# A change to a kernel

A Trainium2 kernel in raw Bass. Each change is traced through the code before it is run; then its result is given, and at the end why.

## The inputs

From the reference program:

~~~python
D_MODEL = 1024
BATCH = 1
SEQ = 256
DEPTH = 1
GRID_W = 64
CTX_LEN = 256
EPS = 1e-6
N_MOD = 6
SGU_WIDTH = 1024
SGU_CHUNK = 128
SGU_GROUPS = 8
SGU_GROUP_DIM = SGU_WIDTH // SGU_GROUPS
GLA_HEADS = 4
GLA_KEY_DIM = D_MODEL // 2
GLA_VAL_DIM = D_MODEL
GLA_HEAD_K = GLA_KEY_DIM // GLA_HEADS
GLA_HEAD_V = GLA_VAL_DIM // GLA_HEADS
GLA_RANK = 16
GLA_GATE_NORMALIZER = 16.0
GLA_CHUNK = 64
D_FF = 2816
CONV_K = 3
IN_SPLITS = (SGU_WIDTH, SGU_WIDTH, GLA_KEY_DIM, GLA_VAL_DIM, D_MODEL, D_MODEL, GLA_KEY_DIM, GLA_VAL_DIM, 2 * GLA_RANK)
D_IN = sum(IN_SPLITS)
OFF_KVG = sum(IN_SPLITS[:6])
DEPTH_2 = 2
N_MIXERS = 2
N_META = 16
GDN_HEADS = 8
GDN_HEAD_DIM = 128
GDN_WIDTH = GDN_HEADS * GDN_HEAD_DIM
GDN_CONV = 4
CHUNK = 64
META_PAD = (-N_META) % CHUNK
SC_WIDTH = D_MODEL
SC_CONV = 3
FFN_CONV = 3
N_LAYERS_A = (DEPTH_2 + 1) // 2
N_LAYERS_B = DEPTH_2 // 2
ALPHA = (2.0 * DEPTH_2) ** 0.25
BETA_INIT = (8.0 * DEPTH_2) ** -0.25
LN_EPS = 1e-5
RMS_EPS = 1e-6
L2_EPS = 1e-6
def setup_inputs(seed=0):
    out = dict(first_inputs(seed))
    for name, value in second_inputs(seed + 1).items():
        if name != "x":
            out[name + "_2"] = value
    return out
def setup_inputs(seed=0):
    import zlib
    import numpy as np
    out = dict(_drawn_inputs(seed))
    spreads = {}
    factors = {'c_ctx': 3.712,
     'b_ada': 4.296,
     'sgu_ln_g': 7.745,
     'sgu_ln_b': 64.0,
     'sgu_b': 3.903,
     'gla_b2': 8.0,
     'gla_norm_g': 4.202,
     'ffn_conv_b': 8.0,
     'a_norm_2': 22.965}
    for name, (base, spread) in spreads.items():
        noise = np.random.default_rng([zlib.crc32(name.encode()), seed]).standard_normal(out[name].shape)
        drawn = base * np.exp(spread * noise) if base else spread * noise
        out[name] = __import__('jax').numpy.asarray(drawn.astype(out[name].dtype))
    for name, factor in factors.items():
        out[name] = (out[name] * factor).astype(out[name].dtype)
    return out
~~~

## The kernel

This version passes the check below. Parts that the changes do not touch are left out, as marked.

~~~python
from contextlib import ExitStack
import numpy as np
import concourse.bass as bass
from concourse import mybir
F32 = mybir.dt.float32
F32R = mybir.dt.float32r
I32 = mybir.dt.int32
ALU = mybir.AluOpType
ACT = mybir.ActivationFunctionType
ds = bass.ds
P = 128
D = 1024
# ... lines 13 to 56 left out
def bass_two_blocks(nc, a, out):
    ctx = ExitStack()
    with ctx:
# ... lines 60 to 224 left out
        hi_ready, lo_ready, unit_used, banks_free = sems("hi_ready lo_ready unit_used banks_free")
# ... lines 226 to 304 left out
        def in_halves(i, p):
            return i == 0 and 4 <= p < KF - 2
# ... lines 307 to 503 left out
        def _(pe):
# ... lines 505 to 561 left out
            def up(i, n, ops, split, conv0=0, val0=0, norm=None):
# ... lines 563 to 583 left out
                def pair_of_tiles(pair, p, early=False):
# ... lines 585 to 589 left out
                    step = tile_in_halves if in_halves(i, p) else tile
# ... lines 591 to 1285 left out
        def _(act):
# ... lines 1287 to 1293 left out
            def round_unit(u, s):
                act.wait_ge(landed[s], u * 4 + 16 - 4 * s)
                fn(w_hi[:, s], w_raw[:, s], ACT.Copy).then_inc(hi_ready, 1)
            def lin(name, evac, its=None, after=None):
                u0 = UNIT0[name]
                with act.Fori(*(its or (0, TILES_OF[name] // 4))) as it:
                    for s in range(SLOTS):
# ... lines 1301 to 1303 left out
                        round_unit(it * 4 + (u0 + s + 4), s)
                        if after is not None:
                            after(it * 4 + s)
            def down(i, after, its=(0, 2)):
                u0 = UNIT0[f"down{i}"]
                with act.Fori(*its) as it:
                    for j in range(4):
                        for b in range(3):
                            n = 3 * j + b
                            act.wait_ge(unit_used, it * 12 + (u0 + n + 1))
                            round_unit(it * 12 + (u0 + n + 4), n % SLOTS)
                        if after is not None:
                            after(it * 4 + j)
            def down_end(i, after):
                u0 = UNIT0[f"down{i}"]
                for n in range(12, 24):
                    act.wait_ge(unit_used, u0 + n + 1)
                    if u0 + n + 4 < UNITS:
                        round_unit(u0 + n + 4, n % SLOTS)
# ... lines 1323 to 1371 left out
            round_unit(0, 0)
            mod_rows(2)
            round_unit(1, 1)
            modulated(1)
            round_unit(2, 2)
            mod_rows(3)
            round_unit(3, 3)
# ... lines 1379 to 1386 left out
            def units(name, evac, a_, b_):
                u0 = UNIT0[name]
                for u in range(a_, b_):
                    act.wait_ge(unit_used, u0 + u + 1)
                    evac(u, u % SLOTS)
                    round_unit(u0 + u + 4, u % SLOTS)
# ... lines 1393 to 1485 left out
            act.wait_ge(vs_var, 2)
            for n in range(2):
                fn(mv[:, n, 2:3], mv[:, n, 1:2], ACT.Sqrt, bias=eps6[:, 0:1]).then_inc(vs_std, 1)
            nc.scalar.preload_act_table(ACT.Gelu)
            units("w_u", evac_u, 0, 1)
            keys(1, (2, 3))
            units("w_u", evac_u, 1, 4)
            context_state(1)
            units("w_u", evac_u, 4, 8)
            nc.scalar.preload_act_table(ACT.Silu)
            units("w_r", evac_r, 0, 8)
            nc.scalar.preload_act_table(ACT.Sigmoid)
            act.wait_ge(sgu_done, 4)
            for b in range(4):
                act.wait_ge(o_done, b + 1)
                fn(osq[:].rearrange("p h v t -> p (h v) t")[:, b::4], banks[4 + b][:, :].rearrange("p (k t) -> p k t", k=2),
                   ACT.Square).then_inc(osq_ready, 1)
            split(S_GU, half1[0], gu, gated, 0)
            lin("w_ga", lambda t, s: fn(ga[:, ds(t, 1)], banks[s][:, 0:N1].unsqueeze(1), ACT.Sigmoid).then_inc(banks_free, 1))
            for b in range(2):
                act.wait_ge(oms_done, b + 1)
                fn(orstd[:, 2 * b:2 * b + 2], banks[b][:, :].rearrange("p (h t) -> p h t", h=2), ACT.Sqrt,
                   bias=eps6[:, 0:1]).then_inc(ostd_ready, 1)
                act.wait_ge(ostd_ready, b + 1)
                act.sem_inc(banks_free, 3 if b else 1)
            nc.scalar.preload_act_table(ACT.Sigmoid)
            lin("w_gb", lambda t, s: fn(gb[:, ds(t, 1)], banks[s][:, 0:N1].unsqueeze(1), ACT.Sigmoid).then_inc(banks_free, 1))
            for k in range(KD):
                act.wait_ge(ob_ready, k % 4 + 1)
                if k >= 4:
                    act.wait_ge(split_ready, 8 * S_O + k - 3)
                fn(half0[0][:, k], pair_bank(k), ACT.Copy, scale=column("gla_norm_g", k)).then_inc(split_hi, 1)
            lin("w_br_a", None)
            def round_merged(t):
                act.wait_ge(merged, t + 1)
                fn(half1[0][:, t], pair_bank(t), ACT.Copy).then_inc(split_hi, 1)
            u0 = UNIT0["w_br_b"]
            for t in range(KD):
                act.wait_ge(unit_used, u0 + t + 1)
                if t:
                    round_merged(t - 1)
                if t == KD - 1:
                    round_merged(t)
                round_unit(u0 + t + 4, t % SLOTS)
            nc.scalar.preload_act_table(ACT.Sqrt)
            fn(n_hi[:, :, N1:], mod[:, 0, 24:32].unsqueeze(2).broadcast_to([P, KD, 2]), ACT.Copy)
            u0, t0 = UNIT0["w_o"], TILE0["w_o"]
            for t in range(KD):
                act.wait_ge(unit_used, u0 + t + 1)
                round_unit(u0 + t + 4, t % SLOTS)
                act.wait_ge(banks_free, t0 + t + 5)
                fn(sq[:, t, 0:N1], new_x(t), ACT.Square).then_inc(sq_ready, 1)
                fn(x[:, t], new_x(t), ACT.Copy)
                fn(n_hi[:, t, 0:N1], new_x(t), ACT.Copy, scale=gain[:, 2, t:t + 1]).then_inc(split_hi, 1)
            root(RMS_F, N1, 0)
            act.wait_ge(unit_used, UNIT0["up0"] + 1)
            round_unit(UNIT0["up0"] + 4, 0)
            for k in range(KD):
                act.wait_ge(normed, k + 1)
                fn(half1[0][:, k], normed_in(k), ACT.Identity, bias=mod[:, 0, 24 + k:25 + k]).then_inc(split_hi, 1)
                if k == 2:
                    act.wait_ge(unit_used, UNIT0["up0"] + 2)
                    round_unit(UNIT0["up0"] + 5, 1)
            act.wait_ge(unit_used, UNIT0["up0"] + 3)
            round_unit(UNIT0["up0"] + 6, 2)
            def ffn(i, n, f, w_center, bias, first=0):
                u0, j0 = UNIT0[f"up{i}"], KF * i
                nc.scalar.preload_act_table(f)
                def centre(pair, p):
                    if p:
                        act.wait_ge(unit_used, pair * 2 + (u0 + 1))
                    else:
                        act.wait_ge(conv_scaled, 2)
                    if p >= 4:
                        act.wait_ge(act_done, pair + (j0 - 3))
                    if in_halves(i, p):
                        fn(half_sum[:, 0], banks[banks_of(p)[0]][:, N1:], ACT.Copy).then_inc(half_copied, 1)
                        round_unit(pair * 2 + (u0 + 4), 2 * (p % 2))
                        act.wait_ge(half_added, pair * 2 - 7)
                    kw = {"scale": pv[:, ds(pair + w_center, 1)]}
# ... lines 1566 to 1572 stand in the diff
                    fn(g_hi[:, ds(pair, 1), first:n], banks[banks_of(p)[1]][:, first:n].unsqueeze(1), ACT.Copy).then_inc(g_rounded, 1)
                def value(pair, p):
                    act.wait_ge(unit_used, pair * 2 + (u0 + 2))
                    if in_halves(i, p):
                        fn(half_sum[:, 1], banks[banks_of(p)[1]][:, N1:], ACT.Copy).then_inc(half_copied, 1)
                    round_unit(pair * 2 + (u0 + 5), 2 * (p % 2) + 1)
                def activate(pair, p):
                    act.wait_ge(conv_seq, convolved(i, pair) if p < KF - 1 else TAPS0[i] + TAPS[i] * KF)
                    fn(gbuf[:, p % 2, first:n], cbuf[:, p % 4, first:n], f).then_inc(act_done, 1)
                def step(pair, p):
                    centre(pair, p)
                    if p >= 2:
# ... lines 1585 to 1590 stand in the diff
                pairs(act, 4, KF, step)
                round_g(KF - 2, KF - 2)
                activate(KF - 1, KF - 1)
                round_g(KF - 1, KF - 1)
            ffn(0, N1, ACT.Gelu, PV["conv1_w"] + 4 * KF, PV["conv1_b"])
            nc.scalar.preload_act_table(ACT.Sqrt)
            down(0, square_after("down0"))
            root(RMS_END, N1, 0)
            act.wait_ge(gdn_in, 112)
            fn(wba_hi[:], wba[:], ACT.Copy).then_inc(wba_rounded, 1)
            act.wait_ge(stage_in, 80)
            split(S_H, whole2[0], h, normed, 8)
            u0, t0 = UNIT0["a_in"], TILE0["a_in"]
            def region(p):
                return ((kr, qr, vr)[p // HN])[:, p % HN]
            def tap3(p):
                act.wait_ge(unit_used, u0 + p + 1)
                if p == 16:
                    act.wait_ge(stage_done, DONE["hq"])
                w = PV["a_conv"] + 3 * 24 + A_ORDER[p]
                fn(region(p), banks[p % SLOTS][:, 0:N2], ACT.Copy, scale=pv[:, w:w + 1]).then_inc(conv_evac, 1)
            def gate(p):
                act.wait_ge(unit_used, u0 + p + 1)
                if p == 24:
                    act.wait_ge(stage_done, DONE["kt0"])
                    act.wait_ge(banks_free, t0 + 23 + 5)
                fn(sz[:, p - 24, Z0:], banks[p % SLOTS][:, Z0:N2], ACT.Silu).then_inc(banks_free, 1)
            def rounded(p):
                act.wait_ge(unit_used, u0 + p + 1)
                round_unit(u0 + p + 4, p % SLOTS)
            def activated(p):
                act.wait_ge(banks_free, t0 + p + 5)
                fn(region(p), region(p), ACT.Silu).then_inc(conv4_act, 1)
            def squared(p):
                act.wait_ge(conv4_act, p + 1)
                if p == HN:
                    act.wait_ge(stage_done, DONE["hk"])
                fn(ksq[:, p % HN], region(p), ACT.Square).then_inc(ksq_ready, 1)
            def prefill(c):
                cn = CHUNKS[c][1]
                fn(cb[c]["uu"][0:cn], ident[0:cn, 0:cn].unsqueeze(1).broadcast_to([cn, HN, cn]), ACT.Copy) \
                    .then_inc(uu_filled, 1)
            def decay(c, n):
                cn = CHUNKS[c][1]
                act.wait_ge(dd_ready, n)
                fn(cb[c]["dd"][0:cn], cb[c]["dd"][0:cn], ACT.Exp).then_inc(dd_exp, 1)
            def product_out(c, n):
                cn = CHUNKS[c][1]
                for i, ((heads, src), b) in enumerate(zip(heads_in(f"kk{c}", cn, cn), BANKS[f"kk{c}"])):
                    act.wait_ge(mt_scaled, n + i)
                    fn(cb[c]["mt"][0:cn, heads], src, ACT.Copy).then_inc(mt_ready, 1)
                    act.wait_ge(mt_ready, n + i)
                    act.sem_inc(taken[b], 1)
            def out_half(name, dst, cols, rows, i=0, ready=None, **kw):
                act.wait_ge(stage_done, DONE[name])
                b = BANKS[name][i]
                heads, src = heads_in(name, cols, rows)[i]
                ins = fn(dst[0:rows, heads], src, ACT.Copy, **kw)
                ins.then_inc(taken[b], 1)
                if ready is not None:
                    act.wait_ge(taken[b], TURN[name, b] + 1)
                    act.sem_inc(ready, 1)
            def flipped(name, c, dst):
                cn = CHUNKS[c][1]
                out_half(name, cb[c][dst], cn, cn)
            nc.scalar.preload_act_table_set("natural_log_exp_and_others")
            tap3(0)
            act.wait_ge(gdn_in, 112)
            act.wait_ge(stage_done, DONE["ba"])
            fn(tok[:, 0], banks[5][32:32 + HN, 0:N2], ACT.Copy)
            link(fn(tok[:, 5], banks[5][0:HN, 0:N2], ACT.Abs, bias=hb[:, 1:2]))
            act.sem_inc(abs_ready, 1)
            link(fn(tok[:, 5], tok[:, 5], ACT.Exp, scale=-1.0))
            fn(hb[:, 2:3], hb[:, 0:1], ACT.Exp)
            fn(tok[:, 5], tok[:, 5], ACT.Ln, bias=1.0).then_inc(log1p_ready, 1)
            rounded(0)
            tap3(1)
            rounded(1)
            for lv in range(1, LOG2P):
                b = 4 if lv <= 4 else 7
# ... lines 1671 to 1867 left out
            def before_norm(i, name, units, split, late, shifts=None):
                j, u0, tk = i - LN0, UNIT0[name], slice(LN_FROM[i - LN0], N2)
                saved = [0]
                def rounds(t, first, last):
                    for u in range(u0 + units * t + first, u0 + units * t + last):
                        act.wait_ge(unit_used, u + 1)
                        round_unit(u + 4, u % SLOTS)
# ... lines 1875 to 1927 left out
            def ffn_normed(i, norm, conv0, val0, w_center):
                u0, j0, q0 = UNIT0[f"up{i}"], KF * i, scaled_before(i)
                def columns(pair, p):
# ... lines 1931 to 1934 left out
                    round_unit(pair * 2 + (u0 + 4), 2 * (p % 2))
# ... lines 1936 to 1945 left out
                def value(pair, p):
                    act.wait_ge(unit_used, pair * 2 + (u0 + 2))
                    fn(cols[:, p % 4, 2:4], banks[banks_of(p)[1]][:, N2:N2W], ACT.Copy).then_inc(cols_ready, 1)
                    round_unit(pair * 2 + (u0 + 5), 2 * (p % 2) + 1)
# ... lines 1950 to 1996 left out
            def cx_columns(p, half):
# ... lines 1998 to 2000 left out
                round_unit(u + 4, u % SLOTS)
# ... lines 2002 to 2014 left out
            for t in range(KD):
                act.wait_ge(unit_used, u0 + t + 1)
                fn(cols[:, t % 4, 0:2], banks[t % SLOTS][:, N2:N2W], ACT.Copy).then_inc(cols_ready, 1)
                round_unit(u0 + t + 4, t % SLOTS)
# ... lines 2019 to 2027 left out
            for u in range(u0, u0 + 12):
                act.wait_ge(unit_used, u + 1)
                round_unit(u + 4, u % SLOTS)
# ... lines 2031 to 2042 left out
        def _(dve):
# ... lines 2044 to 2385 left out
            def ffn(i, n, taps, first=0):
# ... lines 2387 to 2405 left out
                def step(pair, p):
                    seq = first_half(i, pair - 1)
                    if in_halves(i, p):
# ... lines 2409 to 2425 left out
                    if in_halves(i, p):
# ... lines 2427 to 3163 left out
~~~

## The check

Each version is built for the chip and then run in the instruction-level simulator with its race detector on. The run must end, and the outputs must be finite and agree with the reference within bounds. A version can fail by a data race, a semaphore race, a deadlock, NaN or inf, wrong values, a read of memory that it has not written, or a refusal by the build. The simulator fills memory that was never written with NaN and refuses most reads of bytes that still belong to an earlier tile.

## Change 1, to the kernel above

~~~diff
--- before.py
+++ after.py
@@ -1566,7 +1566,7 @@
                     if bias is not None:
                         kw["bias"] = pv[:, ds(pair + bias, 1)]
                     fn(cbuf[:, p % 4, first:n], banks[banks_of(p)[0]][:, first:n], ACT.Identity, **kw).then_inc(centre_done, 1)
-                    if p > 1 and not in_halves(i, p):
+                    if p > 2 and not in_halves(i, p):
                         round_unit(pair * 2 + (u0 + 4), 2 * (p % 2))
                 def round_g(pair, p):
                     act.wait_ge(glu_done, pair + (j0 + 1))
@@ -1585,6 +1585,9 @@
                         round_g(pair - 2, p - 2)
                     if p >= 1:
                         value(pair, p)
+                        if p == 1:
+                            act.wait_ge(unit_used, u0 + 5)
+                            round_unit(u0 + 8, 0)
                         activate(pair - 1, p - 1)
                 for p in range(4):
                     step(p, p)
~~~

### Trace

1. The diff, in order.
 - Hunk 1, in `centre`: the guard on `round_unit(pair * 2 + (u0 + 4), 2 * (p % 2))` goes from `p > 1` to `p > 2`. It touches `w_raw`, `w_hi`, `landed`, `hi_ready`.
 - Hunk 2, in `step`: at `p == 1`, between `value` and `activate`, it adds `act.wait_ge(unit_used, u0 + 5)` and `round_unit(u0 + 8, 0)`.

2. Which unit does hunk 1 drop? The guard differs only at p=2, where `in_halves(0, 2)` is false since it needs p >= 4. The call dropped is unit 2*2+u0+4 = u0+8, slot 2*(2%2) = 0. Hunk 2 issues `round_unit(u0 + 8, 0)`: same unit, same slot. No unit is lost or doubled; p=3 still rounds u0+10 into slot 2, and p=4 and later take the `in_halves` branch or the plain one as before.

3. `hi_ready` counts units, so order matters. The prelude rounds u0+4 (slot 0), u0+5 (slot 1), u0+6 (slot 2). Step 0 rounds nothing, since p=0 and `value` needs p >= 1. Step 1: `centre` rounds nothing, `value(1)` rounds u0+7 into slot 3, then the new line rounds u0+8 into slot 0. Step 2: `centre` none, `value(2)` rounds u0+9 into slot 1. Step 3: u0+10, u0+11. The order 4, 5, 6, 7, 8, 9, 10, 11 equals the old one, so every count means the same unit.

4. Is slot 0 of `w_hi` free when u0+8 lands there? Its earlier occupant is u0+4, the centre weights of pair 2. The added wait `unit_used >= u0 + 5` is the value that `centre(2)` waits for: pair*2 + u0+1 = u0+5. The old call had this same threshold in front of it, so the overwrite follows the same PE use.

5. Is `w_raw` slot 0 loaded? `round_unit` itself waits `landed[s] >= u * 4 + 16 - 4 * s`; with s=0 and u=u0+8 the value is unchanged. That load refills a slot last read for u0+4, whose high rounding was done in the prelude. The low-part lines and DMA lines are left out. The printed part puts no later ACT instruction between the refill and u0+4's consumption.

6. What now sits behind the new wait? `activate(0, 0)` waits `conv_seq`, writes `gbuf` slot 0 and increments `act_done`; it used to be ahead of the u0+5 wait. A cycle needs PE's unit u0+4 to depend on `act_done` for pair 0 or on something after it.
 - Weights: u0+4 is rounded in the prelude, and u0+5, u0+6, u0+7 come before the new wait too.
 - The preceding PE units, pair 1's centre and value, were passed by `unit_used >= u0+3` and `>= u0+4` in `centre(1)` and `value(1)`.
 - Centre PSUM bank: pair 0's centre result is read by `centre(0)`, which ACT has issued, and by the DVE taps. The taps must end before `activate(0)`, which waits on `conv_seq`, so they do not depend on it.
 - Value PSUM bank: pair 0's is held at least until `round_g(0)`, after `glu_done`. But `round_g(0)` comes after `centre(2)` in the step, and `centre(2)` already waits for u0+5. So u0+4 cannot have needed `round_g(0)`.

7. That leaves one narrow link: PE, or the low-part rounding of u0+4, standing behind the DVE product of pair 0, which needs `act_done`. The PE bank waits (lines 563 to 589) and the DVE step (2387 to 2425) are left out. u0+4 is rounded four units ahead, before any pair is processed, and no printed line joins it to `act_done`.

8. Later waits: `centre(2)` repeats `unit_used >= u0+5`, already met. `p >= 4` waits act_done = pair + j0 - 3, so at p=4 it wants 1, given in step 1; counts of `act_done` keep their order. `cbuf` slots p%4 are distinct for 0 to 3. `activate(0)` reads slot 0 before `centre(4)` rewrites it, as before.

9. Neighbours on ACT: `value(1)` then Copy into slot 0, different bytes from slot 3; `activate` reads `cbuf` and writes `gbuf`. Operands are those of the old `round_unit`, legal SBUF to SBUF.

10. Weighing: bytes and semaphore order are preserved, with slot 0 closed by `act.wait_ge(unit_used, u0 + 5)`. The riskiest point is `activate(0)` held behind PE's unit u0+4; step 6 finds no printed dependence of that unit on it. The forecast is a pass, with a deadlock through an unseen wait as the remaining danger.

Verdict before the run: it passes the check (chance of passing: 69 in 100).

### Result

The version passed the check. It also gave the right result on a Trainium2 chip.

## Why change 1 passed

A near version failed with a data race:

~~~text
RaceCondition: Single-core race (core 0)
WRITE(w_hi_50) without proper synchronization with prior op READ(w_hi_50) which is PE instruction #2209, but this WRITE is only synchronized with PE instructions through #2208.
Prior Instruction I-3258 :  PE Matmult out=[dt.float32@bank4_set:[[512, 128], [1, 256]]] in=[dt.float32r@a_parts_52_set+7936:[[8192, 128], [1, 256]], dt.float32r@w_hi_50_set+896:[[4096, 128], [1, 128]]] start_tensor_calc=False stop_tensor_calc=True tile_size=(128, 128) tile_position=(0, 0)  update:S[unit_used]++1
[cut]
~~~

From that version to this one:

~~~diff
--- before.py
+++ after.py
@@ -1587,4 +1587,5 @@
                         value(pair, p)
                         if p == 1:
+                            act.wait_ge(unit_used, u0 + 5)
                             round_unit(u0 + 8, 0)
                         activate(pair - 1, p - 1)
~~~

The rule comes from the code: `round_unit` may write unit u into its `w_hi` slot only after `unit_used` shows that PE finished unit u-4. Hunk 1 removes the p=2 call for unit 2*2+u0+4 = u0+8, slot 0, which stood behind `centre(2)`'s wait for 4+u0+1 = u0+5. Hunk 2 issues the same unit and slot in step 1, where the last wait was `value(1)`'s, 2+u0+2 = u0+4. That value covers units up to u0+3 only; slot 0 still holds u0+4. The line that keeps it right is `act.wait_ge(unit_used, u0 + 5)`.

The near version differs by exactly that line. Its message reports a write to `w_hi_50` against the read by PE instruction #2209, a matmul that carries `update:S[unit_used]++1`, with the write synchronized only through #2208. That fits a wait one count short: most likely the last matmul of u0+4 against the moved rounding.

The order into `hi_ready` stays u0+7, u0+8, u0+9, and the earlier wait closes no cycle in the run.

The trace in hindsight. The forecast was right. Step 4 decided it: the added wait has the threshold that `centre(2)` gave the old call, 5 past u0. Recounted, the unit and slot in step 2, the rounding order in step 3, and the `act_done` value 4+j0-3 = 1 in step 8 hold for `ffn(0, ...)`. Step 7 rested on left-out PE and DVE lines, and step 5 left the low-part and load lines open. The passing run settles both doubts for this version: no deadlock and no race on the raw or low-part slots was reported. The chip run also gave the right result.

To carry over. When a rounding into a rotating weight slot is moved earlier, compute the `unit_used` value that the last wait before its new place guarantees, and check that it covers the unit four back in that slot; then check that units still reach `hi_ready` in the same order.
